# A change to a kernel

A Trainium2 kernel in raw Bass. Each change is traced through the code before it is run; then its result is given, and at the end why.

## The inputs

From the reference program:

~~~python
D_MODEL = 1024
BATCH = 1
SEQ = 256
DEPTH = 2
DEC_BATCH = 8
DEC_SEQ = 4
PAST_LEN = 2048
PAGE_SIZE = 128
MIX_WIDTH = D_MODEL
CONV_WIDTH = MIX_WIDTH // 2
CONV_K = 3
DN_HEADS = 4
DN_HEAD_DIM = (MIX_WIDTH - CONV_WIDTH) // DN_HEADS
DN_WIDTH = DN_HEADS * DN_HEAD_DIM
DN_CONV_K = 4
DN_CHUNK = 64
D_FF = 2816
N_EXPERTS = 8
TOP_K = 2
D_EXPERT = D_FF // 2
N_DENSE = (DEPTH + 1) // 2
N_MOE = DEPTH // 2
DEEPNORM_ALPHA = (2.0 * DEPTH) ** 0.25
DEEPNORM_BETA = (8.0 * DEPTH) ** -0.25
LN_EPS = 1e-5
RMS_EPS = 1e-6
OFF_CB = 0
OFF_CC = OFF_CB + CONV_WIDTH
OFF_CH = OFF_CC + CONV_WIDTH
OFF_QKV = OFF_CH + CONV_WIDTH
OFF_Z = OFF_QKV + 3 * DN_WIDTH
OFF_BETA = OFF_Z + DN_WIDTH
OFF_A = OFF_BETA + DN_HEADS
P_TOTAL = OFF_A + DN_HEADS
kernel_name = 'hymba_conv_gdn_deepnorm_adaln_step'
F32 = jnp.float32
_drawn_inputs = setup_inputs
def setup_inputs(seed: int = 0) -> dict:
    key = jax.random.key(seed)
    ks = jax.random.split(key, 32)
    nrm = jax.random.normal
    d = D_MODEL
    dt = jnp.exp(jax.random.uniform(ks[10], (DEPTH, DN_HEADS), F32, np.log(1e-3), np.log(1e-1)))
    return {
        'x_prompt': nrm(ks[0], (BATCH, SEQ, d), F32),
        'x_sample': nrm(ks[1], (DEC_BATCH, DEC_SEQ, d), F32),
        'state_conv': nrm(ks[2], (DEPTH, DEC_BATCH, CONV_K - 1, CONV_WIDTH), F32),
        'state_dn_conv': nrm(ks[3], (DEPTH, DEC_BATCH, DN_CONV_K - 1, 3 * DN_WIDTH), F32),
        'state_dn': 0.1 * nrm(ks[4], (DEPTH, DEC_BATCH, DN_HEADS, DN_HEAD_DIM, DN_HEAD_DIM), F32),
        'c_prompt': nrm(ks[5], (BATCH, d), F32),
        'c_sample': nrm(ks[6], (DEC_BATCH, d), F32),
        'w_in': nrm(ks[7], (DEPTH, d, P_TOTAL), F32) * d ** -0.5,
        'conv_w': nrm(ks[8], (DEPTH, CONV_K, CONV_WIDTH), F32) * CONV_K ** -0.5,
        'dn_conv_w': nrm(ks[9], (DEPTH, DN_CONV_K, 3 * DN_WIDTH), F32) * DN_CONV_K ** -0.5,
        'a_log': jnp.log(jax.random.uniform(ks[11], (DEPTH, DN_HEADS), F32, 1.0, 16.0)),
        'dt_bias': dt + jnp.log(-jnp.expm1(-dt)),
        'dn_norm_w': 1.0 + 0.02 * nrm(ks[12], (DEPTH, DN_HEAD_DIM), F32),
        'w_out': nrm(ks[13], (DEPTH, MIX_WIDTH, d), F32) * MIX_WIDTH ** -0.5 * DEEPNORM_BETA,
        'w_ada': nrm(ks[14], (DEPTH, d, 6 * d), F32) * d ** -0.5 * 0.2,
        'b_ada': 0.02 * nrm(ks[15], (DEPTH, 6 * d), F32),
        'ln_g': 1.0 + 0.02 * nrm(ks[16], (DEPTH, 2, d), F32),
        'ln_b': 0.02 * nrm(ks[17], (DEPTH, 2, d), F32),
        'w_ff_gate': nrm(ks[18], (N_DENSE, d, D_FF), F32) * d ** -0.5,
        'w_ff_up': nrm(ks[19], (N_DENSE, d, D_FF), F32) * d ** -0.5,
        'w_ff_down': nrm(ks[20], (N_DENSE, D_FF, d), F32) * D_FF ** -0.5 * DEEPNORM_BETA,
        'w_router': nrm(ks[21], (N_MOE, d, N_EXPERTS), F32) * d ** -0.5,
        'b_router': 0.01 * nrm(ks[22], (N_MOE, N_EXPERTS), F32),
        'w_exp_gate': nrm(ks[23], (N_MOE, N_EXPERTS, d, D_EXPERT), F32) * d ** -0.5,
        'w_exp_up': nrm(ks[24], (N_MOE, N_EXPERTS, d, D_EXPERT), F32) * d ** -0.5,
        'w_exp_down': nrm(ks[25], (N_MOE, N_EXPERTS, D_EXPERT, d), F32) * D_EXPERT ** -0.5 * DEEPNORM_BETA,
    }
def setup_inputs(seed=0):
    import zlib
    import numpy as np
    out = dict(_drawn_inputs(seed))
    spreads = {}
    factors = {'dn_norm_w': 7.359, 'b_router': 4.078}
    for name, (base, spread) in spreads.items():
        noise = np.random.default_rng([zlib.crc32(name.encode()), seed]).standard_normal(out[name].shape)
        drawn = base * np.exp(spread * noise) if base else spread * noise
        out[name] = jnp.asarray(drawn.astype(out[name].dtype))
    for name, factor in factors.items():
        out[name] = (out[name] * factor).astype(out[name].dtype)
    return out
~~~

## The kernel

This version passes the check below. Parts that the changes do not touch are left out, as marked.

~~~python
from contextlib import ExitStack
import concourse.bass as bass
from concourse import mybir
F32 = mybir.dt.float32
F32R = mybir.dt.float32r
ALU = mybir.AluOpType
ACT = mybir.ActivationFunctionType
AX_X = mybir.AxisListType.X
P = 128
D = 1024
KT = D // P
NP_ = 256
# ... lines 13 to 15 left out
N = NP_ + NS
# ... lines 17 to 29 left out
NE = 8
DX = FF // 2
XT = DX // P
# ... lines 33 to 42 left out
W_IN = [('k', 8), ('k', 9), ('q', 6), ('q', 7), ('v', 10), ('v', 11),
# ... lines 44 to 49 left out
UNIT = 32
MOVING = 2 * N // UNIT - 1
NSLOT = (NE + MOVING) * UNIT
TT = 96
NTT = N // TT
SETS = 7
PER = P // UNIT
assert NE + MOVING == PER * (SETS - 1) + 1
# ... lines 58 to 60 left out
XS += [('down', h, k) for h in range(2) for k in range(XT)]
NX = len(XS)
LASTK = {'gate': KT - 1, 'up': KT - 1, 'down': XT - 1}
DOWN0 = XS.index(('down', 0, 0))
DOWN1 = XS.index(('down', 1, 0))
# ... lines 66 to 68 left out
def width(s):
    return WIDTH[XS[s][1]] if XS[s][0] != 'down' else 512
def set_of(j):
    return NE // PER + j // PER
# ... lines 73 to 79 stand in the diff
for _x in range(6):
    AT7[DOWN0 + 3 + _x // 3, 2 * (_x % 3)] = ('rest', _x % 3, _x // 3)
for _h in range(2):
    for _x in range(2):
        AT7[(DOWN0 + 5, DOWN1 + 6)[_h], 2 * _x] = ('gate', _h, _x)
for _c in range(3):
    AT7[DOWN1 + 2 + _c, 0] = ('out', _c)
IN7 = [('iota',)] + [AT7[_at] for _at in sorted(AT7)]
UG_CUT = (0, NSLOT // 2, NSLOT)
NUG = 2 * KT
ROWS = [min(P, N - c * P) for c in range(3)]
# ... lines 91 to 337 left out
        elif s[0] in ('pt', 'wo') and s[3] == 0:
# ... lines 339 to 413 left out
def rep(ap, at, n):
    a = ap.unsqueeze(at)
    shape = list(a.shape)
    shape[at] = n
    return a.broadcast_to(shape)
def program(nc, ins, outs, steps=None):
    steps = STEPS if steps is None else steps
    with ExitStack() as ctx:
# ... lines 422 to 424 left out
        def S(name):
            if name not in sems:
                sems[name] = ctx.enter_context(nc.semaphore(name))
            return sems[name]
        bank = [ctx.enter_context(nc.psum_tensor(f"bank{i}", [P, 512], F32)) for i in range(8)]
        full = [S(f"bank_full{i}") for i in range(8)]
        read = [S(f"bank_read{i}") for i in range(8)]
# ... lines 432 to 446 left out
        ident = sb("ident", [P, P])
        ones = sb("ones", [P, P])
        tri = sb("tri", [P, P])
# ... lines 450 to 472 left out
        base = nc.sbuf_base
        base = (base + 63) // 64 * 64
# ... lines 475 to 543 left out
        X = nc.alloc_sbuf_tensor_at("X", [P, NU, P], F32, offset=hi_at)
# ... lines 545 to 574 left out
        def at_m(name, off, shape, dt=F32):
            n = 1
            for x in shape[1:]:
                n *= x
            assert mask_at + 4 * (off + n) <= limit, (name, mask_at + 4 * (off + n) - limit)
            return nc.alloc_sbuf_tensor_at(name, shape, dt, offset=mask_at + 4 * off)
# ... lines 581 to 585 left out
        assert 4 * 512 * (MOVING - 1) == 4 * BLK * 2 * SPLIT and 2 * RING == RAW
        SGX = nc.alloc_sbuf_tensor_at("SGX", [P, SETS - 1, 512], F32, offset=uh_at)
        SGU = nc.alloc_sbuf_tensor_at("SGU", [P, P], F32, offset=uh_at + 4 * (SETS - 1) * 512)
        ZO = nc.alloc_sbuf_tensor_at("ZO", [P, 3, D], F32, offset=uh_at)
# ... lines 590 to 598 stand in the diff
        YL = at_m("YL", o + SETS * 512, [P, SETS, 512], F32R); o += 2 * SETS * 512
# ... lines 600 to 606 stand in the diff
        GSL = at_m("GSL", o, [P, SETS]); o += 8
# ... lines 608 to 613 stand in the diff
        PR = at_m("PR", o, [TT, NTT, NE]); o += NTT * NE
        EQ = at_m("EQ", o, [TT, NTT, NE]); o += NTT * NE
        SELP = at_m("SELP", o, [TT, 2 * NTT + 1, NE]); o += (2 * NTT + 1) * NE
        SEL = SELP[:, NTT:2 * NTT, :]
# ... lines 618 to 622 left out
        G12 = at_m("G12", o, [TT, 2 * NTT]); o += 8
# ... lines 624 to 627 left out
        AHEAD = at_m("AHEAD", o, [TT, NE]); o += NE
        ENDS = at_m("ENDS", o, [TT, NE]); o += NE
        SHIFT = at_m("SHIFT", o, [TT, NE]); o += NE
        FIRST = at_m("FIRST", o, [TT, NE]); o += NE
# ... lines 632 to 637 stand in the diff
        def weights(s, j):
            if j < NE:
                return XW[:, s % RING, j, 0:width(s)]
            return CPU[:, 0:width(s)] if j == NE + MOVING - 1 else CP[:, j - NE, 0:width(s)]
# ... lines 642 to 656 left out
        def _(sp):
# ... lines 658 to 670 left out
            def step(s, i, base):
# ... lines 672 to 674 left out
                if k == 'start':
                    for c in range(3):
                        rows = min(P, N - c * P)
                        src = ins['x_prompt'][0, c * P:(c + 1) * P, :] if c < 2 else \
                            ins['x_sample'].rearrange("s t d -> (s t) d")
                        sp.dma_start(XIN[0:rows, c, :], src).then_inc(S("x_loaded"), 16)
# ... lines 681 to 746 left out
                elif k == 'moe':
                    w_of = {'gate': ins['w_exp_gate'], 'up': ins['w_exp_up'], 'down': ins['w_exp_down']}
                    for s_, (kind, c, k_) in enumerate(XS):
# ... lines 750 to 762 left out
                        if s_ == RING:
                            sp.dma_start(GLB[:, 0, :], ins['ln_g'][l, 1:2, :].broadcast_to([P, D])).then_inc(S("p_loaded"), 16)
                            sp.dma_start(GLB[:, 1, :], ins['ln_b'][l, 1:2, :].broadcast_to([P, D])).then_inc(S("p_loaded"), 16)
# ... lines 766 to 769 left out
            def then(ins_):
                count[0] += 1
                ins_.then_inc(S("pool_step"), 1)
                pool.wait_ge(S("pool_step"), count[0])
# ... lines 774 to 851 left out
        def _(pe):
# ... lines 853 to 912 left out
            def step(s, i, base):
# ... lines 914 to 916 left out
                if k == 'start':
                    pe.wait_ge(S("ident_made"), 1)
                    pe.wait_ge(S("x_loaded"), 48)
                    for d in range(KT):
                        for c in range(3):
                            rows = min(P, N - c * P)
# ... lines 923 to 925 left out
                elif k == 'params':
# ... lines 927 to 932 left out
                    pe.matmul(bank[1][:, 0:16], ones[0:1, :], ROW[0:1, :], start=True, stop=True).then_inc(full[1], 1)
# ... lines 934 to 1018 left out
                elif k == 'wo':
# ... lines 1020 to 1027 left out
                    elif t == 0:
                        wh = hi[half_of(x)][:, :].rearrange("p (k n) -> p k n", k=KT)
                        wl = lo[half_of(x)][:, :].rearrange("p (k n) -> p k n", k=KT)
                        for ds in [W_LOW[0:6]] + [(d,) for d in W_LOW[6:]]:
                            for y in range(2):
                                if y == 1 and ds[0] == W_LOW[0]:
                                    fill(base, 1)
                                for d in ds:
                                    if y == 0:
                                        pe.wait_ge(S("w_split"), KT * l + W_LOW.index(d) + 1)
# ... lines 1038 to 1055 left out
                elif k == 'gc':
# ... lines 1057 to 1063 left out
                    for b, u0, n_ in ((3, 0, 4), (6, 4, 4), (7, 8, 1)):
                        fill(base, b)
                        pe.matmul(bank[b][:, 0:n_ * P], ones[:, :], GU[:, u0:u0 + n_, :], start=True, stop=True).then_inc(full[b], 1)
# ... lines 1067 to 1204 left out
                elif k == 'c2':
# ... lines 1206 to 1218 left out
                    pe.matmul(bank[3][:, 0:P], WQ[:, 1, :], ident[:, :], start=False, stop=True).then_inc(full[3], 1)
# ... lines 1220 to 1310 left out
                elif k == 'moe':
                    fill(base, 7)
                    pe.matmul(bank[7][0:TT, P:2 * P], ones[:, 0:TT], tri[:, :], start=True, stop=True).then_inc(full[7], 1)
# ... lines 1314 to 1347 left out
                    pe.wait_ge(S("router_dve"), ROUTER_DVE.index("sel_made") + 1)
# ... lines 1349 to 1358 left out
                    for v in range(NUG):
                        d, c0, c1 = v % KT, UG_CUT[v // KT], UG_CUT[v // KT + 1]
                        if v == 0:
# ... lines 1362 to 1365 left out
                            pe.wait_ge(S("onehot_made"), 1)
                        elif v == KT:
                            pe.wait_ge(S("onehot_made"), 2)
# ... lines 1369 to 1401 left out
                    def unit_set(s_, t):
# ... lines 1403 to 1405 left out
                        for q in range(PER if t < SETS - 1 else width(s_) // P):
                            if t < SETS - 1:
                                u = PER * t + q
                                to, w_ = bank[t][UNIT * q:UNIT * q + UNIT, 0:width(s_)], weights(s_, u)
                            else:
                                u = PER * t
                                to, w_ = bank[t][UNIT * q:UNIT * q + UNIT, 0:P], weights(s_, u)[:, q * P:q * P + P]
# ... lines 1413 to 1436 stand in the diff
                        n_f = WIDTH[c] // P
                        if t == SETS - 1:
                            n_ = UNIT * n_f
                            return pe.transpose(bank[7][:, 0:n_], SGU[0:n_, :], ident[0:n_, 0:n_])
                        for f in range(n_f):
                            mm = pe.transpose(bank[7][:, f * P:f * P + P], SGX[:, t, f * P:f * P + P], ident[:, :])
                        return mm
                    def turn_x(c, h):
                        for j in range(4):
                            mm = pe.transpose(bank[7][0:ROWS[c], j * P:j * P + P], xT[:, 4 * h + j, c * P:c * P + ROWS[c]], ident[:, :])
                        return mm
                    def gate_rows(h, x):
                        for j in range(4):
                            g_ = mod[:, l, 5 * KT + 4 * h + j, :]
                            who = g_[:, 0:1].broadcast_to([P, P]) if x == 0 else GSEQ[:, 4 * h + j, :]
                            mm = pe.matmul(bank[7][0:(P, NS)[x], j * P:j * P + P], who, ident[:, :], start=True, stop=True)
                        return mm
                    def scatter(b, c, t):
                        v = slice(c * P, c * P + ROWS[c])
                        pe.matmul(bank[b][0:ROWS[c], :], ST[:, t, v], YH[:, t, :], start=(t == 0), stop=False)
                        return pe.matmul(bank[b][0:ROWS[c], :], ST[:, t, v], YL[:, t, :], start=False, stop=(t == SETS - 1))
# ... lines 1458 to 1462 left out
                    for s_ in range(NX):
                        for t in range(SETS):
                            unit_set(s_, t)
# ... lines 1466 to 1475 stand in the diff
                                    mm = turn_x(*of)
                                elif what == 'gate':
                                    mm = gate_rows(*of)
                                else:
                                    mm = out(*of)
                                mm.then_inc(full[7], 1)
                    pe.wait_ge(read[7], base[7] + len(IN7))
# ... lines 1483 to 1490 left out
        def _(act):
# ... lines 1492 to 1519 left out
            def step(s, i, base):
# ... lines 1521 to 1523 left out
                if k == 'start':
                    act.wait_ge(S("c_loaded"), 32)
                    act.activation(CSI[:, :], CIN[:, :], ACT.Silu).then_inc(S("c_silu"), 1)
                    for d in range(1, KT, 2):
                        got(base, d)
                        act.copy(xT[:, d, :], bank[d][:, 0:N]).then_inc(read[d], 1)
# ... lines 1530 to 1533 left out
                elif k == 'ada':
                    if ada_ends(l, s[2]):
# ... lines 1536 to 1538 left out
                        act.copy(adas[:, :], bank[4][:, :]).then_inc(read[4], 1)
                elif k == 'nu':
# ... lines 1541 to 1543 left out
                    if which == 2:
                        act.wait_ge(full[7], base[7] + 1)
                        act.copy(IOTA[:, 0:P], bank[7][0:TT, P:2 * P]).then_inc(read[7], 1)
# ... lines 1547 to 1572 left out
                elif k == 'ba':
                    got(base, 7)
                    act.copy(pb[:, 0:N - NS], bank[7][:, 0:NP_])
                    act.copy(pb[:, NP_:NP_ + P].rearrange("p (h t) -> p h t", h=H), rep(bank[7][:, NP_:N], 1, H)).then_inc(read[7], 1)
# ... lines 1577 to 1622 left out
                elif k == 'pt':
                    t = s[3]
                    b = t
                    if k == 'pt':
                        what, blk_ = W_IN[s[2]]
# ... lines 1628 to 1640 left out
                        elif what == 'c':
                            got(base, b)
                            act.wait_ge(read[t], base[t])
                            act.copy(CTM[:, t, :], bank[b][:, 0:N]).then_inc(read[b], 1)
# ... lines 1645 to 1678 left out
                elif k == 'st_out':
                    q = s[2]
                    got(base, 5)
                    act.copy(NST2[:, :] if q == 2 else NST[:, q * 512:q * 512 + 512], bank[5][0:27, :]).then_inc(read[5], 1)
# ... lines 1683 to 1700 left out
                elif k == 'mt':
                    for q, b in enumerate((2, 3, 6)):
# ... lines 1703 to 1705 left out
                        act.copy(MT[:, us, :], bank[b][:, 0:w_]).then_inc(read[b], 1)
                elif k == 'wt':
# ... lines 1708 to 1711 left out
                    act.copy(WM[:, :, :, 0:NT], bank[3][:, 0:P].rearrange("p (h q t) -> p h q t", h=H, q=NSEQ)).then_inc(read[3], 1)
                elif k == 'c0':
                    got(base, 7)
                    act.copy(OT[:, :, 0:P], bank[7][:, :].rearrange("p (h t) -> p h t", h=H)).then_inc(read[7], 1)
                elif k == 'c2':
                    got(base, 7)
                    act.copy(OT[:, :, P:NP_], bank[7][:, :].rearrange("p (h t) -> p h t", h=H)).then_inc(read[7], 1)
# ... lines 1719 to 1729 left out
                elif k == 'cs_out':
                    got(base, 6)
                    act.copy(NSC[:, :], bank[6][0:18, :]).then_inc(read[6], 1)
# ... lines 1733 to 1789 left out
                elif k == 'moe':
                    act.wait_ge(S("router_pe"), ROUTER_PE.index("logits_made") + 1)
                    act.copy(pb[:, 0:N], bank[6][:, 0:N]).then_inc(S("logits_copied"), 1)
                    def ut_hi(x):
                        act.wait_ge(S("ut_full"), x + 1)
                        v = slice(x // NTT * 512, x // NTT * 512 + 512)
                        act.copy(UTH[:, x % NTT, v], bank[x][0:TT, :]).then_inc(S("uth_made"), 1)
                    for x in range(3):
                        ut_hi(x)
                    act.wait_ge(S("router_dve"), ROUTER_DVE.index("logits_shifted") + 1)
# ... lines 1800 to 1806 left out
                    def copy(s_, j):
                        act.copy(weights(s_, NE + j).unsqueeze(1),
                                 XW[:, s_ % RING, bass.ds(unit[j], 1), 0:width(s_)]).then_inc(S("act_copied"), 1)
                    for v in range(0, NUG, 2):
                        act.wait_ge(S("ug_full"), v + 1)
                        c0, c1 = UG_CUT[v // KT], UG_CUT[v // KT + 1]
                        act.copy(UG[:, v % KT, c0:c1], bank[v % 6][:, 0:c1 - c0]).then_inc(S("ug_read_act"), 1)
# ... lines 1814 to 1819 left out
                        if v // 2 < len(ACT_COPIES):
                            copy(0, ACT_COPIES[v // 2])
                    def read7(what):
                        act.wait_ge(full[7], base[7] + IN7.index(what) + 1)
                    for s_ in range(NX):
                        kind, c, k_ = XS[s_]
                        w_ = width(s_)
                        for t in range(SETS):
                            if k_ == LASTK[kind] and kind == 'gate':
                                act.wait_ge(S("x_set"), SETS * s_ + t + 1)
                                dst, src = (SGX[:, t, 0:w_], bank[t][:, 0:w_]) if t < SETS - 1 else \
                                    (SGU[0:w_ // PER, :], bank[t][0:w_ // PER, 0:P])
                                act.activation(dst, src, ACT.Silu).then_inc(S("gate_read"), 1)
# ... lines 1833 to 1838 stand in the diff
                                    act.activation(YH[:, t, :], ZT[:, :], ACT.Copy).then_inc(S("yh_made"), 1)
                            js = [j for j in ACT_COPIES if set_of(j) == t]
                            if js and s_ + 1 < NX:
                                act.wait_ge(S("x_set"), SETS * s_ + t + 1)
                                x_loaded(act, s_ + 1, 0)
                                x_loaded(act, s_ + 1, 1)
                                for j in js:
                                    copy(s_ + 1, j)
                            if (s_, t) not in AT7:
                                continue
# ... lines 1849 to 1855 stand in the diff
                                n_f = WIDTH[x] // P
                                n_ = P if y < SETS - 1 else UNIT
                                act.copy(HX[:, 4 * x:4 * x + n_f, y * P:y * P + n_],
                                         bank[7][:, 0:n_f * n_].rearrange("p (f w) -> p f w", f=n_f)).then_inc(read[7], 1)
                                act.wait_ge(read[7], base[7] + IN7.index(AT7[s_, t]) + 1)
                                act.nop().then_inc(S("h_turned"), 1)
                            elif what == 'rest':
                                read7(AT7[s_, t])
                                x, h = of
                                act.copy(ZO[0:ROWS[x], x, 512 * h:512 * h + 512], bank[7][0:ROWS[x], :]).then_inc(read[7], 1)
                            elif what == 'gate':
                                read7(AT7[s_, t])
                                n_ = (P, NS)[of[1]]
                                act.copy(GT[0:n_, of[1], :], bank[7][0:n_, :]).then_inc(read[7], 1)
# ... lines 1870 to 1884 left out
        def _(dve):
            count = [0]
            count_u = [0]
            def then(ins_):
                count[0] += 1
                ins_.then_inc(S("dve_step"), 1)
                dve.wait_ge(S("dve_step"), count[0])
# ... lines 1892 to 1904 left out
            def centre(q):
                v = xT[:, 2 * q:2 * q + 2, :]
                dve.tensor_tensor(v, v, rep(LNM[:, :], 1, 2), ALU.subtract).then_inc(S("norm_dve"), 1)
            def make_u(U, fac, add, q, wide=True):
# ... lines 1909 to 1911 left out
                dve.tensor_tensor(v, xs, rep(fac[:, d, 1:], 3, NT), ALU.mult).then_inc(S("u_scaled"), 1)
# ... lines 1913 to 1917 left out
                dve.tensor_tensor(v, v, rep(add[:, d, 1:], 3, NT), ALU.add).then_inc(S("u_made"), 1)
# ... lines 1919 to 1929 left out
            def u_low(l, q):
                dve.wait_ge(S("uh_made"), QTR * l + q + 1)
                v = slice(2 * q, 2 * q + 2)
                dve.tensor_tensor(UL[:, v, :], U32[:, v, :], UH[:, v, :].bitcast(F32), ALU.subtract).then_inc(S("u_split"), 1)
            def w_low(l, d, x):
                dve.wait_ge(S("w_hi"), KT * l + W_HI.index(d) + 1)
                dve.tensor_tensor(WIL[:, d, :], x, WIH[:, d, :].bitcast(F32), ALU.subtract).then_inc(S("w_split"), 1)
            def low(n, m, r, b):
# ... lines 1938 to 1940 left out
                dve.tensor_tensor(lo[s_][:, 0:cols], raw[:, (n + b) % RAW, 0:cols],
                                  hi[s_][:, 0:cols].bitcast(F32), ALU.subtract).then_inc(S("lo_made"), 1)
# ... lines 1943 to 1947 left out
            def step(s, i, base):
# ... lines 1949 to 2022 left out
                elif k in ('pt', 'wo'):
# ... lines 2024 to 2041 left out
                    else:
                        what, blk_ = W_IN[s[2]]
# ... lines 2044 to 2147 left out
                elif k == 'ul':
                    dve.wait_ge(S("u_hi_made"), 2 * l + 2)
                    dve.wait_ge(full[1], TILE_FULL[l, 6, 1])
                    for h in range(2):
                        dve.tensor_tensor(UL[:, 4 * h:4 * h + 4, :], UM[:, 4 * h:4 * h + 4, :], UH2[h][:, :, :].bitcast(F32),
                                          ALU.subtract).then_inc(S("u_low_made"), 1)
                elif k == 'ts':
# ... lines 2155 to 2158 left out
                    dve.tensor_tensor(part(lo_x[slot][:, :]), part(raw[:, slot, :]), home[HOMES[j]][:, :, :].bitcast(F32),
                                      ALU.subtract).then_inc(S("tile_split"), 1)
# ... lines 2161 to 2190 left out
                elif k == 'tm':
# ... lines 2192 to 2195 left out
                    dve.tensor_tensor(TTm[:, :, :], rep(ident[:, :], 1, NU), TTm[:, :, :], ALU.subtract).then_inc(S("t_made"), 1)
# ... lines 2197 to 2200 left out
                elif k == 'Y' and s[3] == 'C':
                    got(base, 5)
                    dve.tensor_tensor(TTm[:, DEC, :], TTm[:, DEC, :], bank[5][:, 0:P], ALU.subtract).then_inc(read[5], 1)
                    dve.wait_ge(read[5], base[5] + 1)
                elif k == 'X' and s[2] < 32:
                    for b, v in diagonal(s[3]):
                        got(base, b)
                        dve.tensor_tensor(X[v, 0:DEC, v], bank[b][v, 0:32 * DEC].rearrange("p (u t) -> p u t", u=DEC),
                                          rep(lev[s[2]][v, v], 1, DEC), ALU.mult).then_inc(read[b], 1)
                    for b, _ in diagonal(s[3]):
                        dve.wait_ge(read[b], base[b] + 1)
                elif k == 'Y' and s[2] < 32:
                    for b, v in diagonal(s[3]):
                        got(base, b)
                        both = Tboth[v, :, 0:DEC, v]
                        dve.tensor_tensor(both, both, bank[b][v, :].rearrange("p (x u t) -> p x u t", x=2, u=DEC),
                                          ALU.subtract).then_inc(read[b], 1)
# ... lines 2218 to 2231 left out
                elif k == 'Y':
                    b, bt, us = GRP[s[3]]
                    n_ = len(us)
                    if s[2] >= 32:
                        for to, up, down in corners(s[2]):
# ... lines 2237 to 2243 left out
                            dve.tensor_tensor(v, v, src(up), ALU.subtract).then_inc(read[b], 1)
# ... lines 2245 to 2257 left out
                elif k == 'c1':
# ... lines 2259 to 2262 left out
                    dve.tensor_tensor(V[:, DEC, :], bank[3][:, 0:P], WQ[:, 0, :], ALU.subtract).then_inc(read[3], 1)
# ... lines 2264 to 2303 left out
                elif k == 'lnm':
                    which = 2 * l + s[2]
                    o_ = which * KT
                    g_, b_ = pT[:, 1, o_:o_ + KT], pT[:, 1, 32 + o_:32 + o_ + KT]
# ... lines 2308 to 2318 left out
                    dve.tensor_scalar(LNM[:, :], bank[6][:, 0:N], 1.0 / D, None, ALU.mult).then_inc(S("norm_dve"), 1)
# ... lines 2320 to 2325 left out
                    dve.scalar_tensor_tensor(LNR[:, :], bank[7][:, 0:N], 1.0 / D, MSQ[:, :], ALU.mult,
                                             ALU.subtract).then_inc(S("norm_dve"), 1)
# ... lines 2328 to 2330 left out
                elif k == 'nu':
# ... lines 2332 to 2340 left out
                    def scale(q):
                        v = xT[:, 2 * q:2 * q + 2, :]
                        dve.tensor_tensor(v, v, rep(LNR[:, :], 1, 2), ALU.mult).then_inc(S("norm_dve"), 1)
# ... lines 2344 to 2366 left out
                elif k == 'ffn':
                    dve.wait_ge(S("sd_stored"), 16)
                    dve.wait_ge(S("sp_stored"), 16)
                    def finish(r, c):
# ... lines 2371 to 2383 left out
                        dve.tensor_tensor(HL[:, bass.ds(j * 2, 2), :], HF[:, :, :], HH[:, bass.ds(j * 2, 2), :].bitcast(F32),
                                          ALU.subtract).then_inc(S("h_split"), 1)
# ... lines 2386 to 2415 left out
                elif k == 'moe':
# ... lines 2417 to 2426 left out
                    dve.wait_ge(S("router_pe"), ROUTER_PE.index("logits_turned") + 1)
# ... lines 2428 to 2436 left out
                    dve.tensor_tensor(PR[:, :, :], lg, rep(top, 2, NE), ALU.subtract).then_inc(S("router_dve"), 1)
# ... lines 2438 to 2442 left out
                    def ut_lo(x):
                        dve.wait_ge(S("uth_made"), x + 1)
                        v = slice(x // NTT * 512, x // NTT * 512 + 512)
                        dve.tensor_tensor(UTL[:, x % NTT, v], bank[x][0:TT, :], UTH[:, x % NTT, v].bitcast(F32),
                                          ALU.subtract).then_inc(S("utl_made"), 1)
                    ut_lo(0)
                    then(dve.tensor_scalar(IOTA[:, 2 * P:4 * P], IOTA[:, 0:2 * P], float(2 * P), None, ALU.add))
                    dve.wait_ge(S("router_pe"), ROUTER_PE.index("placed") + 1)
                    place = bank[6][0:TT, 4 * NE:7 * NE].rearrange("p (c j) -> p c j", c=NTT)
                    then(dve.tensor_tensor(TMP8[:, :, :], rep(bank[6][0:TT, 7 * NE:8 * NE], 2, NE),
                                           rep(IOTA[:, UNIT - 1:NE * UNIT:UNIT], 1, NE), ALU.is_gt))
                    then(dve.tensor_reduce(UNITS[:, :], TMP8[:, :, :], AX_X, ALU.add))
                    then(dve.tensor_tensor(TMP8[:, :, :], rep(UNITS[:, :], 1, NE), BEFORE[:, :, :], ALU.mult))
                    dve.tensor_tensor(SLOT[:, :, :], place, rep(FIRST[:, :], 1, NTT), ALU.add)
                    then(dve.tensor_reduce(AHEAD[:, :], TMP8[:, :, :], AX_X, ALU.add))
                    then(dve.tensor_tensor(SHIFT[:, :], AHEAD[:, :], BEYOND[:, :], ALU.add))
                    then(dve.scalar_tensor_tensor(OVER[:, :, :], place, UNIT + 0.5, rep(SHIFT[:, :], 1, NTT), ALU.is_gt, ALU.mult))
                    then(dve.tensor_tensor(SLOT[:, :, :], SLOT[:, :, :], OVER[:, :, :], ALU.add))
                    def picked(to, src):
                        then(dve.tensor_tensor(PICK[:, :, :, :], rep(src, 1, 2), SE[:, :, :, :], ALU.mult))
                        then(dve.tensor_reduce(to.rearrange("p (x c) -> p x c", x=2), PICK[:, :, :, :], AX_X, ALU.add))
                    picked(S12[:, :], SLOT[:, :, :])
                    def onehot(v):
                        for c in range(NTT):
                            op = dve.tensor_scalar(OH[:, c, v], IOTA[:, v], S12[:, c:c + 1], None, ALU.is_equal)
                        then(op)
                        for c in range(NTT):
                            op = dve.scalar_tensor_tensor(OH[:, c, v], IOTA[:, v], S12[:, NTT + c:NTT + c + 1],
                                                          OH[:, c, v].bitcast(F32), ALU.is_equal, ALU.add)
                        op.then_inc(S("onehot_made"), 1)
                    onehot(slice(UG_CUT[0], UG_CUT[1]))
                    ut_lo(1)
                    ut_lo(2)
                    ut_lo(3)
                    ut_lo(4)
# ... lines 2478 to 2483 stand in the diff
                    then(dve.tensor_reduce(XIDF[:, :], TMPX[:, :, :], AX_X, ALU.add))
                    dve.tensor_scalar(XID[:, :], XIDF[:, :], NE - 1.0, None, ALU.min).then_inc(S("units_known"), 1)
                    def gates():
                        dve.wait_ge(S("router_exp"), 1)
                        then(dve.tensor_tensor(PR[:, :, :], PR[:, :, :], SEL[:, :, :], ALU.mult))
                        then(dve.tensor_reduce(top, PR[:, :, :], AX_X, ALU.add))
                        then(dve.reciprocal(top, top))
                        then(dve.tensor_tensor(PR[:, :, :], PR[:, :, :], rep(top, 2, NE), ALU.mult))
# ... lines 2492 to 2500 stand in the diff
                    def copy(s_, j):
                        dve.tensor_copy(weights(s_, NE + j).unsqueeze(1),
                                        XW[:, s_ % RING, bass.ds(unit[j], 1), 0:width(s_)]).then_inc(S("dve_copied"), 1)
# ... lines 2504 to 2506 left out
                    for v in range(1, NUG, 2):
# ... lines 2508 to 2510 left out
                        copy(0, DVE_COPIES[v // 2])
                        if v == 3:
                            gates()
                    for j in DVE_COPIES[NUG // 2:]:
                        copy(0, j)
                    def mixed(b, c, h, signal, n_):
                        v = slice(512 * h, 512 * h + 512)
                        r_ = ROWS[c]
                        dve.tensor_tensor(ZT[0:r_, :], bank[b][0:r_, :], GT[0:r_, c // 2, :], ALU.mult).then_inc(signal, 1)
                        dve.wait_ge(signal, n_)
                        then(dve.tensor_tensor(ZO[0:r_, c, v], ZT[0:r_, :], ZO[0:r_, c, v], ALU.add))
                        return dve.bn_stats(BS[0:r_, c, h, :], ZO[0:r_, c, v])
                    for s_ in range(NX):
                        kind, c, k_ = XS[s_]
                        w_ = width(s_)
                        for t in range(SETS):
                            if k_ == LASTK[kind] and kind == 'up':
                                dve.wait_ge(S("x_set"), SETS * s_ + t + 1)
                                dve.wait_ge(S("gate_read"), SETS * c + t + 1)
                                v, src = (SGX[:, t, 0:w_], bank[t][:, 0:w_]) if t < SETS - 1 else \
                                    (SGU[0:w_ // PER, :], bank[t][0:w_ // PER, 0:P])
                                dve.tensor_tensor(v, v, src, ALU.mult).then_inc(S("up_read"), 1)
                            elif k_ == LASTK[kind] and kind == 'down':
                                if t < SETS - 1:
                                    dve.wait_ge(S("yh_made"), SETS * c + t + 1)
                                    dve.scalar_tensor_tensor(YL[:, t, :], bank[t][:, :], GSL[:, t:t + 1], YH[:, t, :].bitcast(F32),
                                                             ALU.mult, ALU.subtract).then_inc(S("yl_made"), 1)
                                else:
                                    dve.wait_ge(S("x_set"), SETS * s_ + t + 1)
                                    dve.scalar_tensor_tensor(ZT[:, :].rearrange("p (q j) -> p q j", q=PER), rep(bank[t][:, 0:P], 1, PER),
                                                             GSL[:, t:t + 1], rep(MASK4[:, :], 2, P),
                                                             ALU.mult, ALU.mult).then_inc(S("spread"), 1)
                                    dve.wait_ge(S("yh_made"), SETS * c + t + 1)
                                    dve.tensor_tensor(YL[:, t, :], ZT[:, :], YH[:, t, :].bitcast(F32),
                                                      ALU.subtract).then_inc(S("yl_made"), 1)
                            js = [j for j in DVE_COPIES if set_of(j) == t]
                            if js and s_ + 1 < NX:
                                dve.wait_ge(S("x_set"), SETS * s_ + t + 1)
                                x_loaded(dve, s_ + 1, 0)
                                x_loaded(dve, s_ + 1, 1)
                                for j in js:
                                    copy(s_ + 1, j)
# ... lines 2553 to 2566 stand in the diff
                    for c in range(3):
                        dve.wait_ge(S("y_full"), c + 1)
                        then(mixed((7, 0, 1)[c], c, 1, S("y_read"), c + 1))
                        dve.bn_aggr(MV[0:ROWS[c], c, :], BS[0:ROWS[c], c, :, :]).then_inc(S("y_made"), 1)
                    dve.wait_ge(S("p_loaded"), 160 + 32)
                    for c in range(3):
                        rows = ROWS[c]
                        dve.wait_ge(S("y_made"), c + 1)
                        then(dve.scalar_tensor_tensor(ZO[0:rows, c, :], ZO[0:rows, c, :], MV[0:rows, c, 0:1],
                                                      GLB[0:rows, 0, :], ALU.subtract, ALU.mult))
                        dve.wait_ge(S("ln_rstd"), 2 * DEPTH - 1 + 2 * c + 2)
                        dve.scalar_tensor_tensor(ZO[0:rows, c, :], ZO[0:rows, c, :], RS[0:rows, c:c + 1], GLB[0:rows, 1, :],
# ... lines 2579 to 2583 left out
_OUTS = [(1, NP_, D), (NSEQ, NT, D), (DEPTH, 1, CK - 1, CW), (DEPTH, 1, DK - 1, QT * P), (DEPTH, 1, H, P, P),
# ... lines 2585 to 2601 left out
~~~

## The check

Each version is built for the chip and then run in the instruction-level simulator with its race detector on. The run must end, and the outputs must be finite and agree with the reference within bounds. A version can fail by a data race, a semaphore race, a deadlock, NaN or inf, wrong values, a read of memory that it has not written, or a refusal by the build. The simulator fills memory that was never written with NaN and refuses most reads of bytes that still belong to an earlier tile.

## Change 1, to the kernel above

~~~diff
--- before.py
+++ after.py
@@ -73,7 +73,6 @@
 def copied(js, s, t):
     return len(js) * s + sum(set_of(j) <= t for j in js)
 AT7 = {(2, t): ('mask', t) for t in range(SETS)}
-AT7[3, 0] = ('share',)
 for _c in range(len(WIDTH)):
     for _t, _at in enumerate(((1, 0), (1, 2), (1, 4), (1, 6), (2, 1), (2, 3), (2, 5))):
         AT7[2 * KT * (_c + 1) + _at[0], _at[1]] = ('turn', _c, _t)
@@ -590,9 +589,9 @@
         GT = nc.alloc_sbuf_tensor_at("GT", [P, 2, 512], F32, offset=uh_at + 4 * 3 * D)
         UTH = at_m("UTH", 0, [TT, NTT, D], F32R)
         UTL = at_m("UTL", NTT * D, [TT, NTT, D], F32R)
-        OH = at_m("OH", 2 * NTT * D, [TT, NTT, NSLOT], F32R)
+        OH = at_m("OH", 2 * NTT * D, [TT, NTT, NSLOT + P - UNIT], F32R)
         HX = at_m("HX", 0, [P, XT, NSLOT])
-        o = XT * NSLOT
+        o = max(XT * NSLOT, 2 * NTT * D + NTT * (NSLOT + P - UNIT))
         CPU = at_m("CPU", o, [P, 512]); o += 512
         UG = at_m("UG", o, [P, KT, NSLOT])
         YH = at_m("YH", o, [P, SETS, 512], F32R)
@@ -600,7 +599,7 @@
         assert KT * NSLOT <= 2 * SETS * 512
         ST = at_m("ST", o, [P, SETS, N], F32R); o += SETS * N
         GLB = at_m("GLB", o, [P, 2, D]); o += 2 * D
-        ZT = at_m("ZT", o, [P, 512]); o += 512 + 256
+        ZT = at_m("ZT", o, [P, 512]); o += 512 + 224
         BS = at_m("BS", o, [P, 3, 2, 6]); o += 40
         MV = at_m("MV", o, [P, 3, 2]); o += 8
         RS = at_m("RS", o, [P, 3]); o += 8
@@ -608,6 +607,8 @@
         OWN = at_m("OWN", o, [P, SETS]); o += 8
         MASK4 = at_m("MASK4", o, [P, PER]); o += 8
         M2 = at_m("M2", o, [TT, NTT, 3]); o += 16
+        G3 = at_m("G3", o, [P, SETS, 3]); o += 24
+        GQ = at_m("GQ", o, [P, SETS, 6 * NTT]); o += 6 * NTT * SETS + 2
         o = max(o, (221280 - mask_at) // 4)
         IOTA = at_m("IOTA", o, [TT, NSLOT]); o += NSLOT
         IDX = at_m("IDX", o, [P, NE]); o += NE
@@ -632,6 +633,7 @@
         BEYOND = at_m("BEYOND", o, [TT, NE]); o += NE
         TMPX = at_m("TMPX", o, [TT, MOVING, NE]); o += MOVING * NE
         XIDF = at_m("XIDF", o, [TT, MOVING]); o += MOVING + 7
+        IDM = at_m("IDM", o, [TT, NTT, TT + 6], F32R); o += NTT * (TT + 6) + 6
         GSEQ = at_m("GSEQ", o, [P, KT, NS]); o += KT * NS
         XID = at_m("XID", o, [TT, MOVING], mybir.dt.int32); o += MOVING + 7
         block = ctx.enter_context(nc.Block())
@@ -1413,24 +1415,13 @@
                             mm = pe.matmul(to, x_[:, k_, UNIT * u:UNIT * u + UNIT], w_, start=(k_ == 0), stop=(k_ == LASTK[kind]))
                         mm.then_inc(S("x_set"), 1)
                     def mask(t):
+                        if t == 0:
+                            pe.wait_ge(S("share_made"), 1)
+                        else:
+                            pe.wait_ge(S("share_read"), t)
                         for c in range(NTT):
-                            if t < SETS - 1:
-                                mm = pe.transpose(bank[7][:, c * TT:c * TT + TT], OH[:, c, t * P:t * P + P].bitcast(F32), ident[0:TT, 0:TT])
-                                continue
-                            for q in range(PER):
-                                mm = pe.matmul(bank[7][UNIT * q:UNIT * q + UNIT, c * TT:c * TT + TT],
-                                               OH[:, c, t * P:t * P + UNIT].bitcast(F32), ident[0:TT, 0:TT], start=True, stop=True)
-                        return mm
-                    def share():
-                        pe.wait_ge(S("share_made"), 1)
-                        for t in range(SETS):
-                            for q in range(1 if t < SETS - 1 else PER):
-                                rows, at_ = (slice(0, P), slice(t * P, t * P + P)) if t < SETS - 1 else \
-                                    (slice(UNIT * q, UNIT * q + UNIT), slice(t * P, t * P + UNIT))
-                                for c in range(NTT):
-                                    pe.matmul(bank[7][rows, 4 * t:4 * t + 3], OH[:, c, at_].bitcast(F32), M2[:, c, :],
-                                              start=(c == 0), stop=(c == NTT - 1))
-                                mm = pe.matmul(bank[7][rows, 4 * t + 3:4 * t + 4], IOTA[0:1, at_], ones[0:1, 0:1], start=True, stop=True)
+                            mm = pe.matmul(bank[7][:, c * (TT + 6):c * (TT + 6) + TT + 6], OH[:, c, t * P:t * P + P], IDM[:, c, :],
+                                           start=True, stop=True)
                         return mm
                     def turn_h(c, t):
                         pe.wait_ge(S("up_read"), SETS * c + t + 1)
@@ -1466,10 +1457,10 @@
                             if (s_, t) in AT7:
                                 what, *of = AT7[s_, t]
                                 pe.wait_ge(read[7], base[7] + IN7.index(AT7[s_, t]))
+                                if AT7[s_, t] == ('turn', 0, 0):
+                                    pe.wait_ge(S("share_read"), SETS)
                                 if what == 'mask':
                                     mm = mask(*of)
-                                elif what == 'share':
-                                    mm = share()
                                 elif what == 'turn':
                                     mm = turn_h(*of)
                                 elif what == 'rest':
@@ -1833,6 +1824,7 @@
                             elif k_ == LASTK[kind] and kind == 'down':
                                 if t < SETS - 1:
                                     act.wait_ge(S("x_set"), SETS * s_ + t + 1)
+                                    act.wait_ge(S("gsl_made"), 1)
                                     act.activation(YH[:, t, :], bank[t][:, :], ACT.Copy, scale=GSL[:, t:t + 1]).then_inc(S("yh_made"), 1)
                                 else:
                                     act.wait_ge(S("spread"), c + 1)
@@ -1849,7 +1841,8 @@
                             what, *of = AT7[s_, t]
                             if what == 'mask':
                                 read7(AT7[s_, t])
-                                act.copy(ST[:, of[0], :], bank[7][:, 0:N]).then_inc(read[7], 1)
+                                act.copy(ST[:, of[0], :].rearrange("p (c w) -> p c w", c=NTT),
+                                         bank[7][:, 0:NTT * (TT + 6)].rearrange("p (c w) -> p c w", c=NTT)[:, :, 0:TT]).then_inc(read[7], 1)
                             elif what == 'turn':
                                 read7(AT7[s_, t])
                                 x, y = of
@@ -2478,6 +2471,9 @@
                     ut_lo(5)
                     then(dve.tensor_scalar(IOTA[:, 4 * P:NSLOT], IOTA[:, 0:NSLOT - 4 * P], float(4 * P), None, ALU.add))
                     onehot(slice(UG_CUT[1], UG_CUT[2]))
+                    dve.wait_ge(S("onehot_made"), 2)
+                    dve.tensor_copy(OH[:, :, NSLOT:].rearrange("p c (q w) -> p c q w", w=UNIT),
+                                    rep(OH[:, :, NSLOT - UNIT:NSLOT].bitcast(F32), 2, PER - 1))
                     then(dve.scalar_tensor_tensor(ENDS[:, :], UNITS[:, :], float(UNIT), AHEAD[:, :], ALU.mult, ALU.add))
                     then(dve.tensor_tensor(TMPX[:, :, :], rep(ENDS[:, :], 1, MOVING),
                                            rep(IOTA[:, UNIT - 1:MOVING * UNIT:UNIT], 2, NE), ALU.is_lt))
@@ -2492,9 +2488,21 @@
                         picked(G12[:, :], PR[:, :, :])
                         dve.tensor_copy(M2[:, :, 0], S12[:, 0:NTT])
                         dve.tensor_tensor(M2[:, :, 1], G12[:, 0:NTT], G12[:, NTT:2 * NTT], ALU.subtract)
-                        dve.tensor_copy(M2[:, :, 2], G12[:, NTT:2 * NTT]).then_inc(S("share_made"), 1)
+                        then(dve.tensor_copy(M2[:, :, 2], G12[:, NTT:2 * NTT]))
+                        dve.tensor_copy(IDM[:, :, 0:TT], rep(ident[0:TT, 0:TT], 1, NTT))
+                        then(dve.tensor_copy(IDM[:, :, TT:TT + 3], M2[:, :, :]))
+                        dve.tensor_tensor(IDM[:, :, TT + 3:TT + 6], M2[:, :, :], IDM[:, :, TT:TT + 3].bitcast(F32),
+                                          ALU.subtract).then_inc(S("share_made"), 1)
                         dve.tensor_copy(GSEQ[:, :, :].rearrange("p k (s t) -> p k s t", t=NT),
                                         rep(mod[:, l, 5 * KT:6 * KT, 1:], 3, NT))
+                        then(dve.tensor_reduce(OWN[:, 0:1], tri[:, :], AX_X, ALU.add))
+                        for t in range(1, SETS - 1):
+                            dve.tensor_scalar(OWN[:, t:t + 1], OWN[:, 0:1], -1.0, t * P + P + 1.0, ALU.mult, ALU.add)
+                        for q in range(PER):
+                            op = dve.tensor_scalar(OWN[UNIT * q:UNIT * q + UNIT, SETS - 1:SETS], OWN[UNIT * q:UNIT * q + UNIT, 0:1],
+                                                   -1.0, NSLOT - UNIT + P - UNIT * q + 1.0, ALU.mult, ALU.add)
+                        then(op)
+                        dve.tensor_scalar(OWN[:, 0:1], OWN[:, 0:1], -1.0, P + 1.0, ALU.mult, ALU.add)
                         then(dve.tensor_reduce(MASK4[:, :], ident[:, :].rearrange("p (q j) -> p q j", q=PER), AX_X, ALU.add))
                     dve.wait_ge(S("units_known"), 1)
                     unit = {j: dve.value_load(XID[0:1, j:j + 1], min_val=0, max_val=NE - 1) for j in DVE_COPIES}
@@ -2553,14 +2561,17 @@
                             if (s_, t) not in AT7:
                                 continue
                             what, *of = AT7[s_, t]
-                            if what == 'share':
-                                dve.wait_ge(full[7], base[7] + IN7.index(AT7[s_, t]) + 1)
-                                g_ = bank[7][:, 0:4 * SETS].rearrange("p (t x) -> p t x", x=4)
-                                dve.tensor_copy(OWN[:, :], g_[:, :, 3])
-                                then(dve.tensor_copy(GSL[:, :], g_[:, :, 2]))
-                                then(dve.tensor_tensor(OWN[:, :], OWN[:, :], g_[:, :, 0], ALU.is_equal))
-                                then(dve.tensor_tensor(OWN[:, :], OWN[:, :], g_[:, :, 1], ALU.mult))
-                                dve.tensor_tensor(GSL[:, :], GSL[:, :], OWN[:, :], ALU.add).then_inc(read[7], 1)
+                            if what == 'mask':
+                                dve.wait_ge(read[7], base[7] + IN7.index(AT7[s_, t]) + 1)
+                                dve.tensor_copy(GQ[:, t, :].rearrange("p (c x) -> p c x", c=NTT),
+                                                bank[7][:, 0:NTT * (TT + 6)].rearrange("p (c w) -> p c w", c=NTT)[:, :, TT:]).then_inc(
+                                                    S("share_read"), 1)
+                                if t == SETS - 1:
+                                    dve.wait_ge(S("share_read"), SETS)
+                                    then(dve.tensor_reduce(G3[:, :, :], GQ[:, :, :].rearrange("p t (c x) -> p t x c", x=3), AX_X, ALU.add))
+                                    then(dve.tensor_tensor(OWN[:, :], OWN[:, :], G3[:, :, 0], ALU.is_equal))
+                                    then(dve.tensor_tensor(OWN[:, :], OWN[:, :], G3[:, :, 1], ALU.mult))
+                                    dve.tensor_tensor(GSL[:, :], G3[:, :, 2], OWN[:, :], ALU.add).then_inc(S("gsl_made"), 1)
                             elif what == 'out':
                                 dve.wait_ge(full[7], base[7] + IN7.index(AT7[s_, t]) + 1)
                                 then(mixed(7, of[0], 0, read[7], base[7] + IN7.index(AT7[s_, t]) + 1))
~~~

### Trace

1. The diff, in order.
- `AT7`: drops `('share',)` at (3,0), so `IN7` is one shorter.
- `OH` grows to [96,3,896]; `o` becomes a max; the `ZT` pad goes from 256 to 224.
- New `G3`, `GQ` and `IDM` in SBUF.
- PE: `mask` becomes one F32R matmul per `c` into bank 7; `share()` goes; `share_made` and `share_read` gate the masks, and turn (0,0) waits `share_read` ≥ 7.
- ACT: waits `gsl_made`; the `ST` copy picks 96 of every 102 columns.
- DVE: fills the `OH` tail, `IDM` and `OWN`; at each mask copies six columns per `c` to `GQ`; at t=6 forms `GSL`.

2. Sizes. N=288, MOVING=17, NSLOT=800, NTT=3, SETS=7, PER=4, XT=11. `OH` starts at word 2*3*1024=6144 and holds 3*896=2688 words, ending at 8832. `HX` ends at 8800. Does `OH` run into `CPU`? `o = max(XT * NSLOT, ...)` gives 8832, so no. Everything from `CPU` to `ZT` moves by 32 words, and the `ZT` pad takes 32 back, so `BS` to `M2` stay put. `KT*NSLOT`=6400 is still within 7168.

3. Space above. `G3` needs 21 words and is given 24; `GQ` needs 126 and is given 128; `IDM` needs 306 and is given 312. The printed `max(o, (221280 - mask_at) // 4)` may absorb the first two. `mask_at`, `limit` and several small router tensors are left out, so the total cannot be formed; `at_m` asserts on the limit. This remains an open risk of a build refusal, with no printed sign of one.

4. The mask matmul. For t=6 the stationary operand is `OH[:, c, 768:896]`, 96 partitions by 128 columns; the moving one is `IDM[:, c, :]`, 96 by 102. Outputs sit at columns 0, 102 and 204, ending at 306 of 512, all in one bank. Each has `start=True`; does the next start destroy the earlier output? The Trainium skill's PSUM page says `first_mm` clears bits and not data, and nothing accumulates here, so the columns survive. Both operands are F32R, 102 is even, and the output is fp32 on partitions 0 to 127.

5. Who writes those operands? `onehot` writes slots 0 to 799 of `OH`. After `dve.wait_ge(S("onehot_made"), 2)` the copy writes 800 to 895: the destination is [96,3,3,32], and the source is slots 768 to 799 repeated to [96,3,3,32]. It increments nothing itself, but DVE passes many `then` waits before `share_made`, which mask(0) waits for. The UG matmuls run only to slot 800, so the copy does not write what they read. `IDM` columns 0:96 receive the identity, 96:99 receive `M2` and 99:102 the residue; the residue reads 96:99 after `then`, and `M2` was also closed by a `then`. Every byte is written.

6. Does F32R lose the gates? The high part goes through the F32R tile and the residue is `M2 - IDM(high)`. One-hot factors of 1 pass both through, and the sum restores the value closely. Slot numbers to 800 need ten bits; if the high part is rounded, the residue carries the remainder. The only use needing equality is `OWN is_equal G3[...,0]`, with small integers, so the sum comes out exact.

7. `GQ` order. The index is 6c + 3h + x, with h high or low. Reading it as "(c x)" with x=3 gives an outer index 2c+h of six, and the reduction over it adds high, low and all three token groups. That is the intended sum. Shapes: 3*6=18 into `GQ[:, t, :]`, and [P,7,3,6] reduced to [P,7,3].

8. `OWN`. `IOTA[j]` is the column sum of `tri`. `tri` is built in left-out lines; the count test against `IOTA[:, UNIT-1:...]` with `is_gt`, and `place` against `UNIT + 0.5`, fit `IOTA[31]`=32, an inclusive upper triangle. Row p then sums to 128-p.
- t=0: 129-(128-p)=p+1, which is `IOTA[p]`.
- t=3: 3*128+129-(128-p)=385+p, which is `IOTA[384+p]`.
- t=6, partition 32q+w: 768+128-32q+1-(128-32q-w)=769+w for every q, which is `IOTA[768+w]`.

The four replicated groups of the last set therefore agree with the copied `OH` tail. All seven columns are written. Partition starts 0, 32, 64 and 96 each have one SBUF tensor input, so no mixed-quadrant pair arises.

9. Is `OWN[:, 0:1]` rewritten in place too early? `then(op)` stands between the readers and the last rewrite, and the `MASK4` `then` follows it, well before s=2. The Trainium skill gives ScalarE, VectorE and GpSimdE strict FIFO queues, so the last reader's semaphore also covers the earlier readers.

10. The bank 7 hand-off at s=2. `IN7` is iota, then mask 0 to 6 at indices 1 to 7.
- t=0: PE waits `read[7]` ≥ base+1 and `share_made`, then writes. ACT waits `full[7]` ≥ base+2, copies, and takes `read[7]` to base+2. DVE waits for base+2, copies, and takes `share_read` to 1.
- t=3: PE waits `read[7]` ≥ base+4 and `share_read` ≥ 3, so both readers of mask 2 are done.
- t=6: PE needs `share_read` ≥ 6; DVE leaves it at 7.
- Turn (0,0), at s=17, is the next `IN7` entry and waits `share_read` ≥ 7.

ACT and DVE never read the bank together, because DVE waits for ACT's increment. Unit sets use banks 0 to 6. No collision is left.

11. Can this cycle? At (2,t) ACT waits for `x_set` and the loads of s=3, copies, then reads the mask. DVE does likewise and then waits for ACT's increment. PE issues the (2,t) sets before mask(t), so those `x_set` waits are met. PE then waits on DVE for the previous t only. ACT does not wait on DVE there. Loader lines are left out, but loads for s=3 show no printed dependence on later masks. `gates()` ran at v=3, before s=0, so `share_made` arrives. No cycle is visible.

12. The removed `share` block. Its `read[7]` increment goes, and so does its `IN7` entry; the final wait uses `len(IN7)`, so counts agree. It also ordered `GSL` for ACT through PE; now `act.wait_ge(S("gsl_made"), 1)` stands before the scaled copy. DVE's use of `GSL` at t<6 follows `yh_made`; at t=6 it comes later in the same queue, after those waits. `GSEQ` is written after `share_made`, but PE's wait for `share_read` ≥ 7 comes from later DVE instructions, so `gate_rows` is ordered.

13. `HX` overlays `OH`. Its first writer is ACT at turn (0,0), after `full[7]` from a PE transpose that follows mask(6). Matmuls complete in program order by the Trainium skill's TensorE page, so the `OH` reads have ended. The `ST` copy has matching [P,3,96] views.

14. Weighing. No fault follows from the printed lines. The riskiest new access is the second reader of bank 7, the DVE copy to `GQ`; its wait for ACT's increment, `pe.wait_ge(S("share_read"), t)` and the wait before turn (0,0) close it. What is left open is the SBUF total and the overlay of the longer `OH` with earlier phases. The forecast is that it passes.

Verdict before the run: it passes the check (chance of passing: 83 in 100).

### Result

The version passed the check. It also gave the right result on a Trainium2 chip.

## Why change 1 passed

A near version failed with a data race:

~~~text
PsumBankConflict: PSUM bank conflict (core 0): Activation READ(bank7) and the earlier DVE READ(bank7) both use PSUM bank 7, partitions 0-31, and nothing orders them: the earlier instruction is DVE instruction #929 and engine Activation is only synchronized with DVE instructions through #920.
Prior Instruction I-15598 : DVE TensorCopy wait:S[bank_full7]>=54 out=[dt.float32@GQ_154_set:[[126, 128], [1, 18]]] in=[dt.float32@bank7_set+96:[[512, 128], [102, 3], [1, 6]]]  update:S[share_read]++1
Current Instruction I-11966 : ACT TensorCopy wait:S[bank_full7]>=54 out=[dt.float32r@ST_143_set:[[2016, 128], [1, 288]]] in=[dt.float32@bank7_set:[[512, 128], [102, 3], [1, 96]]]  update:S[bank_read7]++1
~~~

From that version to this one:

~~~diff
--- before.py
+++ after.py
@@ -2563,5 +2563,5 @@
                             what, *of = AT7[s_, t]
                             if what == 'mask':
-                                dve.wait_ge(full[7], base[7] + IN7.index(AT7[s_, t]) + 1)
+                                dve.wait_ge(read[7], base[7] + IN7.index(AT7[s_, t]) + 1)
                                 dve.tensor_copy(GQ[:, t, :].rearrange("p (c x) -> p c x", c=NTT),
                                                 bank[7][:, 0:NTT * (TT + 6)].rearrange("p (c w) -> p c w", c=NTT)[:, :, TT:]).then_inc(
~~~

The easiest place to break is bank 7 at each mask. It now has two readers: the Activation copy into `ST` and the DVE copy into `GQ`. Their columns are disjoint, which does not help: the Trainium skill's PSUM page says two engines on one bank and quadrant collide, reads against reads included.

`dve.wait_ge(read[7], base[7] + IN7.index(AT7[s_, t]) + 1)` keeps it right. Only Activation's copy of mask t brings `read[7]` to that value, so the DVE read starts after Activation's has ended. Back to PE, `pe.wait_ge(S("share_read"), t)` stops mask t until the DVE has read mask t-1, and turn (0,0) waits for all seven.

The near version put `full[7]` in the DVE line. Its message shows both copies waiting on `bank_full7` >= 54, Activation synchronized only through DVE #920 and the reader being #929: nothing orders the pair. That the near version would collide on a chip was not run, but the PSUM page measures `PSUM_COLLISION` for such overlapping reads. The removed `share` had the DVE as its only printed reader, waiting on `full[7]`, so no such pair existed there.

The trace in hindsight. The forecast was right. Step 10 decided it: it followed `read[7]` and `share_read` through masks 0, 3 and 6 and saw that the DVE waits for Activation's increment. Step 3 left the SBUF total open, and the build settles that it fits. Step 8 rested on `tri`, built in left-out lines, and step 11 on left-out loader lines; the passing run settles that the values hold and nothing hangs. The chip run also gave the right result.

To carry over. When a change gives a PSUM bank a second reader on another engine in the same quadrant, check that one reader is ordered after the other's completion, for example by a wait for its increment, and not just after the producer's, and that the producer's waits cover both reads before it writes there again.
